# A change to a kernel

A Trainium2 kernel in Tile for eight cores. Each change is traced through the code before it is run; then its result is given, and at the end why.

## The inputs

From the reference program:

~~~python
D_MODEL = 1024
BATCH = 1
SEQ = 512
DEPTH = 2
GRID_W = 64
Q_BLOCK = 128
HEAD_DIM = 64
EPS = 1e-6
A_HEADS = 8
A_KV_HEADS = 2
A_GROUP = A_HEADS // A_KV_HEADS
A_WIDTH = A_HEADS * HEAD_DIM
A_KV_WIDTH = A_KV_HEADS * HEAD_DIM
ROPE_THETA = 10000.0
B_WIDTH = D_MODEL // 2
B_GROUPS = 8
CONV_WIDTH = 31
EVEN_IN = A_WIDTH + 2 * A_KV_WIDTH + 2 * B_WIDTH
EVEN_MIX = A_WIDTH + B_WIDTH
C_HEADS = 8
C_HEAD_DIM = D_MODEL // (2 * C_HEADS)
C_WIDTH = 2 * C_HEADS * C_HEAD_DIM
ODD_IN = 3 * C_WIDTH
REL_BUCKETS = 32
REL_MAX_DIST = 128
MOE_GROUPS = 4
MOE_PER_GROUP = 8
MOE_EXPERTS = MOE_GROUPS * MOE_PER_GROUP
MOE_TOPK = 2
MOE_HIDDEN = 512
MOE_BLOCK = 128
N_EVEN = (DEPTH + 1) // 2
N_ODD = DEPTH // 2
kernel_name = 'hybrid_gqa_conformer_diffattn_hmoe_encoder'
~~~

The reference program's inputs, by name, type and shape, before any split over the cores:

~~~text
x: bfloat16 [1, 512, 1024]
norm_mix: bfloat16 [2, 1024]
norm_ffn: bfloat16 [2, 1024]
norm_final: bfloat16 [1024]
ev_w_in: bfloat16 [1, 1024, 1792]
ev_q_norm: bfloat16 [1, 64]
ev_k_norm: bfloat16 [1, 64]
ev_conv_w: bfloat16 [1, 31, 512]
ev_conv_b: bfloat16 [1, 512]
ev_gn_g: bfloat16 [1, 512]
ev_gn_b: bfloat16 [1, 512]
ev_w_out: bfloat16 [1, 1024, 1024]
od_w_in: bfloat16 [1, 1024, 3072]
od_lam_q1: bfloat16 [1, 64]
od_lam_k1: bfloat16 [1, 64]
od_lam_q2: bfloat16 [1, 64]
od_lam_k2: bfloat16 [1, 64]
od_subln: bfloat16 [1, 128]
od_w_out: bfloat16 [1, 1024, 1024]
rel_bias: bfloat16 [32, 8]
moe_w_group: bfloat16 [2, 1024, 4]
moe_b_group: bfloat16 [2, 4]
moe_w_expert: bfloat16 [2, 1024, 32]
moe_b_expert: bfloat16 [2, 32]
moe_w1: bfloat16 [2, 32, 1024, 512]
moe_w3: bfloat16 [2, 32, 1024, 512]
moe_w2: bfloat16 [2, 32, 512, 1024]
~~~

## The kernel

This version passes the check below. Parts that the changes do not touch are left out, as marked.

~~~python
import math
import numpy as np
import concourse.bass as bass
from concourse import mybir
F32 = mybir.dt.float32
BF = mybir.dt.bfloat16
I32 = mybir.dt.int32
ALU = mybir.AluOpType
ACT = mybir.ActivationFunctionType
AX = mybir.AxisListType
ET = mybir.EngineType
GROUPS = [list(range(8))]
LAM_INIT = 0.8 - 0.6 * math.exp(-0.3)
def input_shard_spec():
    a8 = ("core_a", "core_b", "hbm")
    return {
        "rel_bias": (None, a8),
        "ev_conv_w": (None, None, a8),
        "ev_conv_b": (None, a8),
        "ev_gn_g": (None, a8),
        "ev_gn_b": (None, a8),
    }
def _bucket(rel):
    nb, max_exact = 16, 8
    ret = np.where(rel > 0, nb, 0)
    n = np.abs(rel)
    nf = np.maximum(n, 1).astype(np.float32)
    large = max_exact + (
        np.log(nf / np.float32(max_exact)) / np.float32(math.log(128 / max_exact)) * np.float32(nb - max_exact)
    ).astype(np.int32)
    large = np.minimum(large, nb - 1)
    return ret + np.where(n < max_exact, n, large)
def _constants():
# ... lines 34 to 44 left out
    cf[:, 256:288] = np.tile(64.0 * np.arange(4) + 1, 8)[None, :]
    cf[:, 288:352] = (p[:, None] % 64 == np.arange(64)[None, :]) - 1.0 / 64
    cf[:, 352:368] = np.tile(64 + 128.0 * np.arange(4), 4)[None, :]
# ... lines 48 to 65 left out
def kernel(tc, ins, outs):
    import ml_dtypes
    nc = tc.nc
    ins = {k: v[tuple(slice(None) for _ in v.shape)] for k, v in ins.items()}
    pin = [False]
    class Ordered:
        def __init__(self, eng):
            self.eng = eng
        def __getattr__(self, name):
            f = getattr(self.eng, name)
            if not pin[0] or not callable(f):
                return f
            def call(*a, **k):
                r = f(*a, **k)
                if isinstance(r, bass.BassInstruction):
                    tc.keep_in_program_order(r)
                return r
            return call
    V, S, T, P, D = (Ordered(e) for e in (nc.vector, nc.scalar, nc.tensor, nc.gpsimd, nc.sync))
# ... lines 85 to 90 left out
    bvec_d = nc.dram_tensor("bvec_scratch", [1, 1024], BF)
# ... lines 92 to 94 left out
    with contextlib.ExitStack() as es:
        cpool = es.enter_context(tc.tile_pool(name="consts", bufs=1))
        wpool = es.enter_context(tc.tile_pool(name="weights", bufs=1))
        sp = es.enter_context(tc.tile_pool(name="work", bufs=1))
        sm = es.enter_context(tc.tile_pool(name="small", bufs=1))
        s2p = es.enter_context(tc.tile_pool(name="mid", bufs=2))
        psp = es.enter_context(tc.psum_pool(name="ps", bufs=8))
        def ps(dt=F32):
            return psp.tile([128, 512 if dt == F32 else 1024], dt, tag="ps", name="ps")
        pin[0] = True
        rowa = cpool.tile([8, 128], BF, name="rowa")
        P.dma_start(out=rowa[:], in_=ins["norm_mix"][0:1].rearrange("l (k p) -> (l k) p", p=128))
        rowq = sp.tile([1, 128], BF, name="rowq")
        P.dma_start(out=rowq[:, 0:64], in_=ins["ev_q_norm"])
        P.dma_start(out=rowq[:, 64:128], in_=ins["ev_k_norm"])
        cB = cpool.tile([128, 896], BF, name="cB")
        D.dma_start(out=cB[:], in_=cb_d[:, :])
        win = ins["ev_w_in"][0].rearrange("(k p) n -> p k n", p=128)
        wz = wpool.tile([128, 8, 384], BF, tag="wz", name="wz")
        kvh = pid_sp // 4
        x = ins["x"]
        xf = sp.tile([128, 4, 1024], BF, tag="bigA", name="xf")
# ... lines 117 to 122 left out
        rope = sp.tile([128, 2, 4, 64], F32, tag="f1", name="rope")
        D.dma_start(out=rope[:].rearrange("p a c d -> p (a c d)"), in_=rope_d[:, :])
        cF = cpool.tile([128, 536], F32, name="cF")
# ... lines 126 to 128 left out
        rows = cpool.tile([36, 128], BF, name="rows")
        V.memset(rows[:], 0.0)
        cw2 = cpool.tile([16, 128], BF, name="cw2")
        V.memset(cw2[:], 0.0)
        rowp = sp.tile([1, 72], BF, name="rowp")
        rown = sp.tile([1, 1024], BF, tag="hT", name="rown")
        lamv = cpool.tile([1, 4, 64], BF, name="lamv")
        rbc = cpool.tile([32, 1], BF, name="rbc")
        ohs = sp.tile([32, 1024], BF, tag="oneT", name="ohs")
        wrb = sp.tile([128, 2, 8, 36], BF, tag="xb", name="wrb")
# ... lines 139 to 147 left out
        def after(inst, *deps):
            for d in deps:
                tc.add_manual_dep(inst.ins, d.ins.name,
                                  mybir.DependencyInfo(mybir.DependencyClass.Sync, mybir.DependencyReason.DATA),
                                  reason="dma window")
        chain = []
        def load(which, gate=()):
            for f in which:
                inst = f()
                after(inst, *gate)
                if len(chain) >= 2:
                    after(inst, chain[-2])
                chain.append(inst)
        def moe_tiles():
            return (wpool.tile([128, 4, 8, 512], BF, tag="w1", name="w1"),
                    wpool.tile([128, 4, 8, 512], BF, tag="w3", name="w3"),
                    wpool.tile([128, 4, 4, 1024], BF, tag="w2", name="w2"))
        def moe_loads(l, tiles):
            res = []
            for t, n in zip(tiles, ("moe_w1", "moe_w3", "moe_w2")):
                res.append([
                    (lambda t=t, n=n, g=g: D.dma_start(
                        out=t[:, g],
                        in_=ins[n][l, bass.ds(pid_sp + g * 8, 1)].rearrange("o (k p) n -> p (o k) n", p=128)))
                    for g in range(4)])
            return res
        wout = wpool.tile([128, 8, 1024], BF, tag="wout", name="wout")
# ... lines 175 to 179 left out
        xown = sp.tile([128, 512], BF, name="xown")
# ... lines 181 to 200 left out
        flip = [0]
        def evac(out, in_, scale=None):
            flip[0] ^= 1
            if flip[0]:
                if scale is None:
                    V.tensor_copy(out, in_)
                else:
                    V.tensor_scalar(out, in_, scale, None, ALU.mult)
            else:
                if scale is None:
                    S.copy(out, in_)
                else:
                    S.activation(out, in_, ACT.Copy, scale=scale)
        def rsq(ap):
            n = ap.free_size()
            mh = cF[:, 528:528 + n]
            if len(ap.shape) == 3:
                mh = mh.rearrange("p (a b) -> p a b", a=ap.shape[1])
            P.tensor_tensor(ap, ap, mh, ALU.pow)
        def rstd_of(xt):
            junk = sm.tile([128, 512], BF, name="junk")
            ss = sm.tile([128, 1], F32, name="ss")
            S.activation(junk[:], xt, ACT.Square, accum_out=ss[:])
            pq = ps()
            T.matmul(pq[:, 0:1], lhsT=cF[:, 128:256], rhs=ss[:], start=True, stop=True)
            r = sm.tile([128, 1], F32, name="rstd")
            V.tensor_scalar(r[:], pq[:, 0:1], 1e-6, None, ALU.add)
            rsq(r[:])
            return r
        def normalise(pn, pes, smes, ch):
            rse = s2p.tile([128, 1], F32, name="rse")
            V.reciprocal(rse[:], smes[ch][:])
            V.tensor_scalar(pn[:, ch, :], pes[ch][:], rse[:], None, ALU.mult)
        def exchange(dst, src, **kw):
            with tc.collective(replica_groups=GROUPS, shared_outs=[dst], sems=1) as cc:
                (r,) = cc.sems
                n = cc.remote_dma_broadcast_einops(dst, src, remote_sem=r, **kw)
                cc.wait_inc(r, 16, acquire=[dst])
        def warm(n):
            pw = ps()
            was, pin[0] = pin[0], True
            for _ in range(n):
                T.matmul(pw[:], lhsT=identB, rhs=cB[:, 0:512], start=True, stop=True)
            pin[0] = was
        def residual(pd, xres):
            T.matmul(pd[:], lhsT=identF if xres.dtype == F32 else identB, rhs=xres, start=True, stop=False)
        def out_proj(mix, wt, po, name, hook):
            for r in range(8):
                for dh in range(2):
                    mm = T.matmul(po[dh * 64:(dh + 1) * 64, :], lhsT=mix[:, r, :],
                                  rhs=wt[:, r, dh * 512:(dh + 1) * 512], start=False, stop=(r == 7))
                    if r == 0 and dh == 0:
                        hook(mm)
            xo = sp.tile([128, 512], F32, tag=name, name=name)
            V.tensor_copy(xo[:], po[:])
            return xo
        first_y = [None]
        def moe(l, x1, px1, weights, name, hook, extra=None):
# ... lines 259 to 263 left out
            xT = sp.tile([128, 4, 2, 2, 64], F32, tag="f2", name="xT")
# ... lines 265 to 267 left out
            msg = sp.tile([128, 512], BF, tag="msg", name="msg")
# ... lines 269 to 274 left out
            lg = sm.tile([128, 36], F32, name="lg")
            V.scalar_tensor_tensor(lg[:], plg[:, 0:36], r[:], gbc[:, l * 36:l * 36 + 36], ALU.mult, ALU.add)
            gm = sm.tile([128, 1], F32, name="gm")
            V.reduce_max(gm[:], lg[:, 0:4], axis=AX.X)
            oh = sm.tile([128, 4], F32, name="oh")
            V.tensor_scalar(oh[:], lg[:, 0:4], gm[:], 1.0, ALU.is_ge, ALU.subtract)
            em = sm.tile([128, 32], F32, name="em")
            V.scalar_tensor_tensor(em[:].rearrange("p (g i) -> p g i", g=4),
                                   oh[:].unsqueeze(2).to_broadcast([128, 4, 8]), 1e30,
                                   lg[:, 4:36].rearrange("p (g i) -> p g i", g=4), ALU.mult, ALU.add)
            m8 = sm.tile([128, 8], F32, name="m8")
            V.max(m8[:], em[:])
            nm = sm.tile([128, 2], F32, name="nm")
            V.tensor_scalar(nm[:, 0:1], m8[:, 0:1], -1.0, None, ALU.mult)
            V.tensor_scalar(nm[:, 1:2], gm[:], -1.0, None, ALU.mult)
            ee = sm.tile([128, 32], F32, name="ee")
            S.activation(ee[:], em[:], ACT.Exp, bias=nm[:, 0:1])
            ge = sm.tile([128, 4], F32, name="ge")
            gs = sm.tile([128, 1], F32, name="gs")
            S.activation(ge[:], lg[:, 0:4], ACT.Exp, bias=nm[:, 1:2], accum_out=gs[:])
            ex = sm.tile([128, 32], F32, name="ex")
            den = sm.tile([128, 1], F32, name="den")
            V.scalar_tensor_tensor(ex[:], em[:], m8[:, 1:2], ee[:], ALU.is_ge, ALU.mult, accum_out=den[:])
            dg = sm.tile([128, 1], F32, name="dg")
            V.tensor_tensor(dg[:], den[:], gs[:], ALU.mult)
            rd = sm.tile([128, 1], F32, name="rd")
            V.reciprocal(rd[:], dg[:])
            gmsg = sm.tile([128, 32], BF, name="gmsg")
            V.tensor_scalar(gmsg[:], ex[:], rd[:], None, ALU.mult)
            ev = sp.tile([128, 8, 512], BF, tag="bigB", name="ev")
            gev = sm.tile([128, 8, 32], BF, name="gev")
            with tc.collective(replica_groups=GROUPS, shared_outs=[ev[:], gev[:]], sems=2) as cc:
                ra, rb = cc.sems
                cc.remote_dma_broadcast_einops(ev[:], msg[:], remote_sem=ra, repeat="R p f -> S p R f")
                cc.remote_dma_broadcast_einops(gev[:], gmsg[:], remote_sem=rb, repeat="R p f -> S p R f")
                cc.wait_inc(rb, 16, acquire=[gev[:]])
                cc.wait_inc(ra, 16, acquire=[ev[:]])
            warm(12)
            if extra is not None:
                extra()
            gl = sm.tile([128, 8, 4], F32, name="gl")
# ... lines 316 to 318 left out
            M = sm.tile([128, 9, 4], BF, name="M")
            V.memset(M[:, 8, :], 0.0)
            V.tensor_scalar(M[:, 0:8, :], gl[:], 0.0, None, ALU.is_gt)
            gt = sm.tile([128, 8], BF, name="gt")
# ... lines 323 to 325 left out
            pv = pp[:, 0:36].rearrange("p (r e) -> p r e", e=4)
            T.matmul(pv, lhsT=cB[0:64, 512:640], rhs=M[0:64], start=True, stop=False)
            for R in range(8):
                T.matmul(pv[:, R + 1:9, :], lhsT=cB[0:64, 640:768],
                         rhs=M[0:64, R, :].unsqueeze(1).to_broadcast([64, 8 - R, 4]),
                         start=False, stop=(R == 7))
            rk = sm.tile([128, 9, 4], F32, name="rk")
            V.tensor_copy(rk[:], pv)
            t1 = sm.tile([128, 8, 4], F32, name="t1")
            V.scalar_tensor_tensor(t1[:], rk[:, 0:8, :], 64.0, M[:, 0:8, :], ALU.is_lt, ALU.mult)
            t2 = sm.tile([128, 8, 4], F32, name="t2")
            V.tensor_tensor(t2[:], rk[:, 0:8, :], cF[:, 256:288].rearrange("p (r e) -> p r e", e=4), ALU.add)
            t3 = sm.tile([128, 8, 4], F32, name="t3")
            V.tensor_tensor(t3[:], t1[:], t2[:], ALU.mult)
            slot = sm.tile([128, 8], F32, name="slot")
            V.reduce_sum(slot[:], t3[:], axis=AX.X)
            oneh = sp.tile([128, 8, 256], BF, tag="oneh", name="oneh")
            for R in range(8):
                V.tensor_scalar(oneh[:, R, :], cB[:, 256:512], slot[:, R:R + 1], None, ALU.is_equal)
            nr4 = sm.tile([128, 4, 4], F32, name="nr4")
            V.tensor_tensor(nr4[:], rk[:, 8, :].unsqueeze(2).to_broadcast([128, 4, 4]),
                            cF[:, 352:368].rearrange("p (e k) -> p e k", e=4), ALU.is_gt)
            nr = sm.tile([128, 4], F32, name="nr")
            V.reduce_sum(nr[:], nr4[:], axis=AX.X)
            cum = sm.tile([128, 5], F32, name="cum")
            V.memset(cum[:, 0:1], 0.0)
            for e in range(4):
                V.tensor_tensor(cum[:, e + 1:e + 2], cum[:, e:e + 1], nr[:, e:e + 1], ALU.add)
            bs = sm.tile([128, 4], F32, name="bs")
            V.tensor_scalar(bs[:], cum[:, 0:4], 128.0, -63.0, ALU.mult, ALU.add)
            o1 = sm.tile([128, 8, 4], F32, name="o1")
            V.scalar_tensor_tensor(o1[:], rk[:, 0:8, :], 64.0, M[:, 0:8, :], ALU.is_ge, ALU.mult)
            o2 = sm.tile([128, 8, 4], F32, name="o2")
            V.tensor_tensor(o2[:], rk[:, 0:8, :], bs[:].unsqueeze(1).to_broadcast([128, 8, 4]), ALU.add)
            V.tensor_tensor(o2[:], o2[:], o1[:], ALU.mult)
            ovs = sm.tile([128, 8], F32, name="ovs")
            V.reduce_sum(ovs[:], o2[:], axis=AX.X)
            ej = sm.tile([1, 8, 4], F32, name="ej")
            V.tensor_tensor(ej[:], cum[0:1, 1:5].unsqueeze(1).to_broadcast([1, 8, 4]),
                            cF[0:1, 368:400].rearrange("p (j e) -> p j e", e=4), ALU.is_le)
            ejs = sm.tile([1, 9], F32, name="ejs")
            V.reduce_sum(ejs[:, 0:8], ej[:], axis=AX.X)
            V.tensor_copy(ejs[:, 8:9], cum[0:1, 4:5])
            eji = sm.tile([1, 9], I32, name="eji")
            V.tensor_copy(eji[:], ejs[:])
            def gather(oh_t, n, xg):
                for c in range(4):
                    pgs = [ps(), ps()]
                    for R in range(8):
                        for dh in range(2):
                            h = slice(dh * 64, dh * 64 + 64)
                            T.matmul(pgs[dh][:, 0:n], lhsT=ev[h, R, c * 128:(c + 1) * 128], rhs=oh_t[h, R, :],
                                     start=(R == 0), stop=(R == 7))
                    for dh in range(2):
                        k = dh * 4 + c
                        evac(xg[:, k, :], pgs[dh][:, 0:n], scale=cols[:, 16 + l * 8 + k:17 + l * 8 + k])
            xg = sp.tile([128, 8, 256], BF, tag="xg", name="xg")
            gather(oneh, 256, xg)
            oneT = sp.tile([128, 2, 512], BF, tag="oneT", name="oneT")
            gsl = sm.tile([128, 2], F32, name="gsl")
            pgs_ = ps()
            for sc in range(2):
                po = ps(BF)
                for R in range(8):
                    T.transpose(po[:, R * 64:(R + 1) * 64], oneh[0:64, R, sc * 128:(sc + 1) * 128], identB[0:64, 0:64])
                evac(oneT[:, sc, :], po[:, 0:512])
                for R in range(8):
                    T.matmul(pgs_[:, sc:sc + 1], lhsT=oneh[0:64, R, sc * 128:(sc + 1) * 128], rhs=gt[0:64, R:R + 1],
                             start=(R == 0), stop=(R == 7))
            V.tensor_copy(gsl[:], pgs_[:, 0:2])
            def act_pair(hT, p1, p3, n):
                for o in range(0, n, 256):
                    q = slice(o, o + 256)
                    th = s2p.tile([128, 256], F32, tag="pe0", name="th")
                    S.activation(th[:], p1[:, q], ACT.Tanh, scale=0.5)
                    sg = s2p.tile([128, 256], F32, tag="pe1", name="sg")
                    V.scalar_tensor_tensor(sg[:], th[:], 1.0, p1[:, q], ALU.add, ALU.mult)
                    V.scalar_tensor_tensor(hT[:, q], sg[:], 0.5, p3[:, q], ALU.mult, ALU.mult)
            hT = sp.tile([128, 4, 4, 64], BF, tag="hT", name="hT")
            for e in range(4):
                ph = ps()
                for j, w in enumerate((w1, w3)):
                    for m in range(4):
                        for k in range(8):
                            T.matmul(ph[:, (j * 4 + m) * 64:(j * 4 + m + 1) * 64],
                                     lhsT=w[:, e, k, m * 128:(m + 1) * 128], rhs=xg[:, k, e * 64:(e + 1) * 64],
                                     start=(k == 0), stop=(k == 7))
                act_pair(hT[:, e].rearrange("p m s -> p (m s)"), ph[:, 0:256], ph[:, 256:512], 256)
            ysl = sp.tile([128, 2, 1024], BF, tag="ysl", name="ysl")
            for pr_ in range(2):
                for dh in range(2):
                    py = ps()
                    for m in range(4):
                        for q in range(2):
                            T.matmul(py[q * 64:(q + 1) * 64, :], lhsT=hT[:, pr_ * 2 + q, m, :],
                                     rhs=w2[:, pr_ * 2 + q, m, dh * 512:(dh + 1) * 512],
                                     start=(m == 0), stop=(m == 3))
                    evac(ysl[:, pr_, dh * 512:(dh + 1) * 512], py[:], scale=gsl[:, pr_:pr_ + 1])
            ysrc = sp.tile([128, 8, 512], BF, tag="bigA", name="ysrc")
            for s in range(8):
                pc_ = ps()
                for sc in range(2):
                    for dh in range(2):
                        T.matmul(pc_[dh * 64:(dh + 1) * 64, :], lhsT=oneT[:, sc, s * 64:(s + 1) * 64],
                                 rhs=ysl[:, sc, dh * 512:(dh + 1) * 512], start=(sc == 0), stop=(sc == 1))
                evac(ysrc[:, s, :], pc_[:])
            nrv = nc.values_load(eji[0:1, 8:9], min_val=0, max_val=8,
                                 skip_runtime_bounds_check_because="a core has at most 512 tokens over 4 experts")
            with tc.For_i(0, nrv, 1) as j:
                ee_ = nc.values_load(eji[0:1, bass.ds(j, 1)], engines=(ET.PE,), min_val=0, max_val=3,
                                     skip_runtime_bounds_check_because="expert index of a counted round")
                oho = sp.tile([128, 8, 128], BF, tag="oneh", name="oho")
                for R in range(8):
                    V.tensor_scalar(oho[:, R, :], cB[:, 256:384], ovs[:, R:R + 1], None, ALU.is_equal)
                V.tensor_scalar(ovs[:], ovs[:], -128.0, None, ALU.add)
                xo = sp.tile([128, 8, 128], BF, tag="xg", name="xo")
                gather(oho, 128, xo)
                ooT = sp.tile([128, 512], BF, tag="oneT", name="ooT")
                po = ps(BF)
                pgo = ps()
                for R in range(8):
                    T.transpose(po[:, R * 64:(R + 1) * 64], oho[0:64, R, :], identB[0:64, 0:64])
                evac(ooT[:], po[:, 0:512])
                for R in range(8):
                    T.matmul(pgo[:, 0:1], lhsT=oho[0:64, R, :], rhs=gt[0:64, R:R + 1], start=(R == 0), stop=(R == 7))
                gso = sm.tile([128, 1], F32, name="gso")
                V.tensor_copy(gso[:], pgo[:, 0:1])
                pht = [ps(), ps()]
                for jj, w in enumerate((w1, w3)):
                    for m in range(4):
                        for k in range(8):
                            T.matmul(pht[jj][:, m * 128:(m + 1) * 128],
                                     lhsT=w[:, bass.ds(ee_, 1), k, m * 128:(m + 1) * 128].rearrange("p o n -> p (o n)"),
                                     rhs=xo[:, k, :], start=(k == 0), stop=(k == 7))
                ho = sp.tile([128, 4, 128], BF, tag="hT", name="ho")
                act_pair(ho[:].rearrange("p m s -> p (m s)"), pht[0][:], pht[1][:], 512)
                yo = sp.tile([128, 1024], BF, tag="ysl", name="yo")
                for dh in range(2):
                    py = ps()
                    for m in range(4):
                        T.matmul(py[:], lhsT=ho[:, m, :],
                                 rhs=w2[:, bass.ds(ee_, 1), m, dh * 512:(dh + 1) * 512].rearrange("p o n -> p (o n)"),
                                 start=(m == 0), stop=(m == 3))
                    evac(yo[:, dh * 512:(dh + 1) * 512], py[:], scale=gso[:])
                for s in range(8):
                    pc_ = ps()
                    for dh in range(2):
                        T.matmul(pc_[dh * 64:(dh + 1) * 64, :], lhsT=ooT[:, s * 64:(s + 1) * 64],
                                 rhs=yo[:, dh * 512:(dh + 1) * 512], start=True, stop=True)
                    V.tensor_tensor(ysrc[:, s, :], ysrc[:, s, :], pc_[:], ALU.add)
            yrec = sp.tile([128, 8, 512], BF, tag="bigB", name="yrec")
            exchange(yrec[:], ysrc[:], rearrange="R p S f -> S p R f")
            psu = ps()
            residual(psu, x1[:])
            warm(12)
            for R in range(8):
                mm = T.matmul(psu[:], lhsT=identB, rhs=yrec[:, R, :], start=False, stop=(R == 7))
                if R == 0:
                    first_y[0] = mm
            return psu
        pin[0] = True
        pa = ps(BF)
        T.transpose(pa[:, 0:8], rowa[:], identB[0:8, 0:8])
        colA = cpool.tile([128, 8], F32, name="colA")
        V.tensor_copy(colA[:], pa[:, 0:8])
        pr = ps()
        T.matmul(pr[:, 0:128], lhsT=cB[0:1, 640:768], rhs=rowq[:], start=True, stop=True)
        gqk = cpool.tile([128, 128], F32, name="gqk")
        V.tensor_copy(gqk[:], pr[:, 0:128])
        wlo = sp.tile([128, 8, 128], BF, tag="xg", name="wlo")
        whi = sp.tile([128, 8, 320], BF, tag="oneh", name="whi")
        for k in range(8):
            S.activation(whi[:, k, 0:128], wz[:, k, 0:128], ACT.Copy, scale=colA[:, k:k + 1])
            V.scalar_tensor_tensor(wlo[:, k, :], wz[:, k, 0:128], colA[:, k:k + 1], whi[:, k, 0:128],
                                   ALU.mult, ALU.subtract)
        ss4 = sm.tile([128, 4], F32, name="ss4")
        junk4 = sp.tile([128, 1024], BF, tag="ysl", name="junk4")
        def square_x(ch):
            S.activation(junk4[:], xf[:, ch, :], ACT.Square, accum_out=ss4[:, ch:ch + 1])
        hT0 = sp.tile([128, 8, 512], BF, tag="bigB", name="hT0")
        for k in range(8):
# ... lines 507 to 509 left out
            if k == 7:
                S.copy(hT0[:, k, :], px[:, 0:512])
            else:
                V.tensor_copy(hT0[:, k, :], px[:, 0:512])
            if k in (1, 3, 5):
# ... lines 515 to 517 left out
        rg = cpool.tile([128, 4, 2, 64], F32, tag="rg", name="rg")
        rs = cpool.tile([128, 4, 2, 64], F32, name="rs")
# ... lines 520 to 533 left out
        for ch in range(4):
# ... lines 535 to 542 left out
        wcol = cpool.tile([128, 16], F32, name="wcol")
        V.tensor_scalar(wcol[:], pw_[:, 0:16], 0.5, None, ALU.mult)
        convw = cpool.tile([128, 16, 64], BF, tag="cw", name="convw")
# ... lines 546 to 552 left out
        rs4 = sm.tile([128, 4], F32, name="rs4")
        V.tensor_scalar(rs4[:], ss4[:], 1.0 / 1024, 1e-6, ALU.mult, ALU.add)
        ep4 = sm.tile([128, 4], F32, name="ep4")
        V.tensor_scalar(ep4[:], rs4[:], 1e-6, None, ALU.mult)
        rsq(rs4[:])
        prx = ps()
        for ch in range(4):
            T.matmul(prx[:, ch * 128:(ch + 1) * 128], lhsT=rs4[:, ch:ch + 1].to_broadcast([128, 128]), rhs=identF,
                     start=True, stop=True)
        warm(6)
        mixs = sp.tile([128, 512], BF, tag="mixs", name="mixs")
        hp = sp.tile([128, 544], BF, name="hp")
        P.memset(hp[:], 0.0)
        qk = sp.tile([128, 4, 5, 64], BF, tag="ysl", name="qk")
        vt = sp.tile([128, 4, 64], BF, name="vt")
        zs = [pz[:, 0:384].rearrange("p (c a d) -> p c a d", c=2, a=3) for pz in pzs]
        st = []
        def rope_a(g):
            z, c0 = zs[g], g * 2
            sq = sm.tile([128, 2, 2, 64], F32, tag="sq%d" % g, name="sq")
            S.activation(sq[:], z[:, :, 0:2, :], ACT.Square)
            s2 = sm.tile([128, 2, 2], F32, tag="s2%d" % g, name="s2")
            V.reduce_sum(s2[:], sq[:], axis=AX.X)
            rq = sm.tile([128, 2, 2], F32, tag="rq%d" % g, name="rq")
            V.scalar_tensor_tensor(rq[:], s2[:], 1.0 / 64, ep4[:, c0:c0 + 2].unsqueeze(2).to_broadcast([128, 2, 2]),
                                   ALU.mult, ALU.add)
            rsq(rq[:])
            st.append((sq, rq))
        def rope_b(g):
            z, c0 = zs[g], g * 2
            ta = sm.tile([128, 2, 2, 64], F32, tag="ta%d" % g, name="ta")
            V.tensor_tensor(ta[:], z[:, :, 0:2, :], rg[:, c0:c0 + 2], ALU.mult)
            tb = st[g][0]
            for c in range(2):
# ... lines 587 to 589 left out
                for s in range(2):
                    V.tensor_tensor(tv[:, :, s, :], zz[:, :, 1 - s, :], sv[:, :, s, :], ALU.mult)
            V.tensor_tensor(ta[:], ta[:], tb[:], ALU.add)
            return ta
        def rope_c(g, ta, between=None):
            c0 = g * 2
            V.tensor_tensor(ta[:], ta[:], st[g][1][:].unsqueeze(3).to_broadcast([128, 2, 2, 64]), ALU.mult)
            for (o, i) in ((0, 0), (2, 1)):
                S.copy(qk[:, c0:c0 + 2, o, :], ta[:, :, i, :])
            if between is not None:
                between()
            V.tensor_tensor(qk[:, c0:c0 + 2, 1:5:3, :], ta[:], qk[:, c0:c0 + 2, 0:3:2, :], ALU.subtract)
            S.copy(qk[:, c0:c0 + 2, 3, :], ta[:, :, 1, :])
        def vcopy(g):
            for c in range(2):
                S.activation(vt[:, g * 2 + c, :], zs[g][:, c, 2, :], ACT.Copy, scale=rs4[:, g * 2 + c:g * 2 + c + 1])
        qT = sp.tile([128, 3, 512], BF, tag="qkT", name="qT")
        def qk_transpose(g):
            for a in (1, 0, 2):
                m = 128 if a < 2 else 64
                px = ps(BF)
                for c in range(2):
                    T.transpose(px[0:m, c * 128:(c + 1) * 128],
                                qk[:, g * 2 + c, 2 * a:min(2 * a + 2, 5), :].rearrange("p a d -> p (a d)"), identB)
                (S.copy if a == 1 else V.tensor_copy)(qT[0:m, a, g * 256:(g + 1) * 256], px[0:m, 0:256])
        rope_a(0)
        t0_ = rope_b(0)
        rope_a(1)
        cols = cpool.tile([128, 36], F32, name="cols")
        V.tensor_copy(cols[:], pt[:, 0:36])
        gnh = cpool.tile([128, 2], F32, name="gnh")
# ... lines 621 to 623 left out
        agc = sp.tile([128, 512], F32, tag="f3", name="agc")
        S.copy(agc[:], pag[:])
        rx = sp.tile([128, 512], F32, tag="f2", name="rx")
        S.copy(rx[:], prx[:])
        P.tensor_tensor(agc[:], agc[:], rx[:], ALU.mult)
        vcopy(0)
        qk_transpose(0)
        warm(4)
        thg = sp.tile([64, 512], F32, tag="f1", name="thg")
        S.activation(thg[:], agc[64:128, :], ACT.Tanh, scale=0.5)
        def conv_in():
            V.scalar_tensor_tensor(hp[0:64, 15:527], thg[:], 1.0, agc[0:64, :], ALU.add, ALU.mult)
            P.tensor_copy(hp[64:128, 14:526], hp[0:64, 15:527])
        rope_c(1, t1_, conv_in)
        qk_transpose(1)
        vcopy(1)
        pc = ps()
        T.matmul(pc[64:128, 0:1], lhsT=cF[64:128, 288:352], rhs=cols[64:128, 35:36], start=True, stop=True)
        pT = sp.tile([128, 4, 512], BF, tag="xg", name="pT")
        pn = sp.tile([128, 4, 512], BF, tag="oneh", name="pn")
        pSs = []
        for ch in range(4):
            pS = ps()
            T.matmul(pS[:], lhsT=qT[:, 0, ch * 128:(ch + 1) * 128], rhs=qT[:, 1, :], start=True, stop=False)
            T.matmul(pS[:], lhsT=qT[0:64, 0, ch * 128:(ch + 1) * 128], rhs=qT[0:64, 2, :], start=False, stop=True)
            pSs.append(pS)
        H = slice(64, 128)
        cbc = cpool.tile([128, 1], F32, name="cbc")
        V.tensor_copy(cbc[64:128, :], pc[64:128, 0:1])
        H = slice(64, 128)
        pcv = ps()
        for j in range(16):
            T.matmul(pcv[H, :], lhsT=convw[:, j, :], rhs=hp[:, 2 * j:2 * j + 512], start=(j == 0), stop=(j == 15))
        po = ps()
        def attend(ch, eng):
            px = ps(BF)
            for kc in range(4):
                T.transpose(px[:, kc * 128:(kc + 1) * 128], pn[:, ch, kc * 128:(kc + 1) * 128], identB)
            eng(pT[:, ch, :], px[:, 0:512])
            for kc in range(4):
                T.matmul(po[0:64, ch * 128:(ch + 1) * 128], lhsT=vt[:, kc, :], rhs=pT[:, ch, kc * 128:(kc + 1) * 128],
                         start=(kc == 0), stop=(kc == 3))
        pes, smes = [], []
        hc = sp.tile([128, 512], F32, tag="f2", name="hc")
        sqc = sp.tile([128, 512], BF, tag="sqc", name="sqc")
        rcv = sm.tile([128, 4], F32, name="rcv")
        pvr = ps()
        prb = ps()
        for ch in range(5):
            if ch < 4:
                mx = s2p.tile([128, 1], F32, name="mx")
                V.reduce_max(mx[:], pSs[ch][:], axis=AX.X)
                nmx = s2p.tile([128, 1], F32, name="nmx")
                V.tensor_scalar(nmx[:], mx[:], -0.125, None, ALU.mult)
                pe = s2p.tile([128, 512], BF, tag="pe0", name="pe")
                sme = s2p.tile([128, 1], F32, name="sme")
                S.activation(pe[:], pSs[ch][:], ACT.Exp, bias=nmx[:], scale=0.125, accum_out=sme[:])
                pes.append(pe)
                smes.append(sme)
            if ch == 3:
                S.activation(sqc[H, :], pcv[H, :], ACT.Square, bias=cbc[H, :])
                for c in range(4):
                    T.matmul(pvr[:, c:c + 1], lhsT=sqc[H, c * 128:(c + 1) * 128], rhs=cB[H, 768:769],
                             start=True, stop=True)
            if ch:
                normalise(pn, pes, smes, ch - 1)
            if ch == 4:
                V.tensor_scalar(rcv[:], pvr[:, 0:4], 1e-5, None, ALU.add)
                rsq(rcv[:])
                S.activation(hc[H, :], pcv[H, :], ACT.Identity, bias=cbc[H, :])
            if ch:
                attend(ch - 1, V.tensor_copy if ch == 4 else S.copy)
        for ch in range(4):
            T.matmul(prb[H, ch * 128:(ch + 1) * 128], lhsT=rcv[:, ch:ch + 1].to_broadcast([128, 64]), rhs=identF,
                     start=True, stop=True)
        rv = sp.tile([128, 512], F32, tag="f3", name="rv")
        V.scalar_tensor_tensor(hc[H, :], hc[H, :], gnh[H, 0:1], prb[H, :], ALU.mult, ALU.mult)
        S.activation(rv[H, :], hc[H, :], ACT.Tanh, bias=gnh[H, 1:2])
        V.tensor_scalar(hc[H, :], hc[H, :], gnh[H, 1:2], None, ALU.add)
        S.copy(mixs[0:64, :], po[0:64, :])
        V.scalar_tensor_tensor(mixs[H, :], rv[H, :], 1.0, hc[H, :], ALU.add, ALU.mult)
        po_ = ps()
        residual(po_, xown[:])
        warm(12)
        pin[0] = False
        mix = sp.tile([128, 8, 64], BF, tag="mix", name="mix")
        exchange(mix[:], mixs[:].rearrange("p (s t) -> p s t", s=8), rearrange="R p S t -> S p R t")
        gbc = cpool.tile([128, 72], F32, name="gbc")
        pr2 = ps()
        T.matmul(pr2[:, 0:72], lhsT=cB[0:1, 640:768], rhs=rowp[:], start=True, stop=True)
        V.tensor_copy(gbc[:], pr2[:, 0:72])
        wr = cpool.tile([128, 2, 8, 36], F32, name="wr")
# ... lines 716 to 718 left out
        def w1hook(mm):
            load([l1_[3], l3_[3]], gate=(mm,))
        def w2hook(mm):
            load(l2_
                 + [lambda i=i: D.dma_start(out=wod[:, :, i * 128:(i + 1) * 128],
                                            in_=wodd[:, :, bass.ds(pid_sp * 128 + i * 1024, 128)]) for i in range(3)]
                 , gate=(mm,))
        late = {}
        def late_constants():
            bv = sp.tile([1, 1024], BF, tag="qkT", name="bv")
            for i in range(2):
                pb = ps()
                T.matmul(pb[0:1, :], lhsT=rbc[:], rhs=ohs[:, i * 512:(i + 1) * 512], start=True, stop=True)
                S.copy(bv[:, i * 512:(i + 1) * 512], pb[0:1, :])
            P.dma_start(out=bvec_d[:, :], in_=bv[:])
            lp = sm.tile([1, 2, 64], F32, name="lp")
            V.tensor_tensor(lp[:], lamv[:, 0:4:2, :], lamv[:, 1:4:2, :], ALU.mult)
            ls = sm.tile([1, 2], F32, name="ls")
            V.reduce_sum(ls[:], lp[:], axis=AX.X)
            le = sm.tile([1, 2], F32, name="le")
            S.activation(le[:], ls[:], ACT.Exp)
            nl = sm.tile([1, 1], F32, name="nl")
            V.scalar_tensor_tensor(nl[:], le[:, 1:2], -LAM_INIT, le[:, 0:1], ALU.add, ALU.subtract)
            pl = ps()
            T.matmul(pl[:, 0:1], lhsT=cF[0:1, 400:528], rhs=nl[:], start=True, stop=True)
            nlam = cpool.tile([128, 1], F32, name="nlam")
            V.tensor_copy(nlam[:], pl[:, 0:1])
            gfin = cpool.tile([128, 512], F32, tag="rg", name="gfin")
            pg = ps()
            for dh in range(2):
                T.matmul(pg[dh * 64:(dh + 1) * 64, :], lhsT=cB[0:1, 640:704],
                         rhs=rown[:, dh * 512:512 + dh * 512], start=True, stop=True)
            S.copy(gfin[:], pg[:])
            toep = cpool.tile([128, 896], BF, tag="cw", name="toep")
            bsrc = bvec_d[:, :]
            P.dma_start(out=toep[:], in_=bass.AP(bsrc.tensor, 0, [[1, 128], [1, 896]]))
            late.update(toep=toep, nlam=nlam, gfin=gfin)
        x1 = out_proj(mix, wout, po_, "x1", w1hook)
        wod = wpool.tile([128, 8, 384], BF, tag="wz", name="wod")
        wodd = ins["od_w_in"][0].rearrange("(k p) n -> p k n", p=128)
        wout1 = wpool.tile([128, 8, 1024], BF, tag="wout", name="wout1")
        px2 = moe(0, x1, po_, moe_w, "x2", w2hook, late_constants)
        moe_w1 = moe_tiles()
        m1_, m3_, m2_ = moe_loads(1, moe_w1)
        x2 = sp.tile([128, 512], F32, tag="x2", name="x2")
# ... lines 764 to 768 left out
        xb = sp.tile([128, 512], BF, tag="xb", name="xb")
# ... lines 770 to 773 left out
        hsrc = sp.tile([128, 4, 2, 64], BF, name="hsrc")
# ... lines 775 to 777 left out
        hall = sp.tile([128, 8, 512], BF, tag="bigA", name="hall")
        exchange(hall[:], hsrc[:].rearrange("p c h t -> p (c h t)"), repeat="R p f -> S p R f")
        h5 = hall[:].rearrange("p r (k t) -> p r k t", k=8)
        def wk(k, i):
            c, dh = k // 2, k % 2
            return wod[:, dh * 4 + c, i * 128:(i + 1) * 128]
        pin[0] = True
        warm(12)
        qkT = sp.tile([128, 2, 512], BF, tag="qkT", name="qkT")
        for i in range(2):
            pz = ps()
            for k in range(8):
                mm = T.matmul(pz[:].rearrange("p (r t) -> p r t", r=8), lhsT=wk(k, i), rhs=h5[:, :, k, :],
                              start=(k == 0), stop=(k == 7))
                if i == 0 and k == 0:
                    load([m1_[0], m3_[0], m1_[1], m3_[1], m1_[2], m3_[2], m1_[3]], gate=(mm,))
            (S.copy if i == 0 else V.tensor_copy)(qkT[:, i, :], pz[:])
        pSs = {}
        def scores(ch):
            pSs[ch] = [ps(), ps()]
            for c in range(2):
                h = slice(c * 64, c * 64 + 64)
                T.matmul(pSs[ch][c][:], lhsT=qkT[h, 0, ch * 128:(ch + 1) * 128], rhs=qkT[h, 1, :],
                         start=True, stop=False)
            for c in range(2):
                T.matmul(pSs[ch][c][:], lhsT=cB[:, 128:256], rhs=late["toep"][:, 384 - 128 * ch:896 - 128 * ch],
                         start=False, stop=True)
        scores(0)
        scores(1)
        vd = sp.tile([128, 4, 128], BF, name="vd")
        pvv = ps()
        for c4 in range(4):
            for k in range(8):
                for q in range(2):
                    T.matmul(pvv[q * 64:(q + 1) * 64, c4 * 128:(c4 + 1) * 128], lhsT=h5[:, c4 * 2 + q, k, :],
                             rhs=wk(k, 2), start=(k == 0), stop=(k == 7))
        pT = sp.tile([128, 4, 512], BF, tag="xg", name="pT1")
        pn = sp.tile([128, 4, 512], BF, tag="oneh", name="pn1")
        on = sp.tile([128, 4, 128], BF, tag="sqc", name="on")
        sqj = sp.tile([128, 128], F32, tag="f3", name="sqj")
        mixs1 = sp.tile([128, 512], BF, tag="mixs", name="mixs1")
        w4 = {}
        scal = sm.tile([128, 64], F32, name="scal")
        def small(key):
            w4[key] = scal[:, len(w4):len(w4) + 1]
            return w4[key]
        def maxes(ch):
            for c in range(2):
                V.reduce_max(small(("mx", ch, c)), pSs[ch][c][:], axis=AX.X)
            for c in range(2):
                V.tensor_scalar(small(("nm", ch, c)), w4["mx", ch, c], -0.125, None, ALU.mult)
        pes = {}
        def expo(ch, c):
            pes[ch, c] = s2p.tile([128, 512], BF, tag="pe%d" % c, name="pe")
            S.activation(pes[ch, c][:], pSs[ch][c][:], ACT.Exp, bias=w4["nm", ch, c], scale=0.125,
                         accum_out=small(("se", ch, c)))
        def ratio(ch):
            V.reciprocal(small(("re", ch, 1)), w4["se", ch, 1])
            V.scalar_tensor_tensor(small(("ra", ch, 1)), w4["re", ch, 1], late["nlam"][:], w4["se", ch, 0],
                                   ALU.mult, ALU.mult)
            V.reciprocal(small(("re", ch, 0)), w4["se", ch, 0])
        def combine(ch):
            S.activation(pes[ch, 1][:], pes[ch, 1][:], ACT.Copy, scale=w4["ra", ch, 1])
            (V if ch == 3 else P).tensor_tensor(pn[:, ch, :], pes[ch, 0][:], pes[ch, 1][:], ALU.add)
        def attend1(ch, eng):
            px = ps(BF)
            for kc in range(4):
                T.transpose(px[:, kc * 128:(kc + 1) * 128], pn[:, ch, kc * 128:(kc + 1) * 128], identB)
            eng(pT[:, ch, :], px[:, 0:512])
            for kc in range(4):
                T.matmul(poo[:, ch * 128:(ch + 1) * 128], lhsT=pT[:, ch, kc * 128:(kc + 1) * 128], rhs=vd[:, kc, :],
                         start=(kc == 0), stop=(kc == 3))
        def subln(ch):
            o = poo[:, ch * 128:(ch + 1) * 128]
            S.activation(sqj[:], o, ACT.Square, scale=w4["re", ch, 0], accum_out=small(("ss", ch, 0)))
            V.tensor_scalar(small(("sv", ch, 0)), w4["ss", ch, 0], 1.0 / 128, 1e-5, ALU.mult, ALU.add)
            rsq(w4["sv", ch, 0])
        def subln2(ch):
            o = poo[:, ch * 128:(ch + 1) * 128]
            V.tensor_scalar(on[:, ch, :], o, w4["sv", ch, 0], w4["re", ch, 0], ALU.mult, ALU.mult)
            T.transpose(pot[:, ch * 128:(ch + 1) * 128], on[:, ch, :], identB)
        maxes(0)
        expo(0, 0)
        expo(0, 1)
        S.copy(vd[:].rearrange("p c d -> p (c d)"), pvv[:])
        scores(2)
        maxes(1)
        ratio(0)
        expo(1, 0)
        combine(0)
        expo(1, 1)
        maxes(2)
        ratio(1)
        scores(3)
        poo = ps()
        attend1(0, V.tensor_copy)
        expo(2, 0)
        combine(1)
        expo(2, 1)
        maxes(3)
        ratio(2)
        attend1(1, V.tensor_copy)
        subln(0)
        expo(3, 0)
        combine(2)
        expo(3, 1)
        pot = ps(BF)
        subln2(0)
        subln(1)
        ratio(3)
        combine(3)
        attend1(2, S.copy)
        subln2(1)
        subln(2)
        attend1(3, V.tensor_copy)
        subln2(2)
        subln(3)
        subln2(3)
        V.tensor_scalar(mixs1[:], pot[:, 0:512], cols[:, 32:33], 1.0 - LAM_INIT, ALU.mult, ALU.mult)
        po1 = ps()
        residual(po1, x2[:])
        warm(8)
        pin[0] = False
        mix1 = sp.tile([128, 8, 64], BF, tag="mix", name="mix1")
        exchange(mix1[:], mixs1[:].rearrange("p (s t) -> p s t", s=8), rearrange="R p S t -> S p R t")
        x3 = out_proj(mix1, wout1, po1, "x1", lambda mm: load([m3_[3], m2_[0]], gate=(mm,)))
        px4 = moe(1, x3, po1, moe_w1, "x2", lambda mm: load(m2_[1:], gate=(mm,)))
        r = rstd_of(px4[:])
        fo = sp.tile([128, 512], BF, tag="xb", name="fo")
        V.scalar_tensor_tensor(fo[:], px4[:], r[:], late["gfin"][:], ALU.mult, ALU.mult)
        fall = sp.tile([128, 8, 512], BF, tag="bigA", name="fall")
# ... lines 909 to 913 left out
~~~

## The check

Each version is built for the chip and then run in the instruction-level simulator with its race detector on. The run must end, and the outputs must be finite and agree with the reference within bounds. A version can fail by a data race, a semaphore race, a deadlock, NaN or inf, wrong values, a read of memory that it has not written, or a refusal by the build. The simulator fills memory that was never written with NaN and refuses most reads of bytes that still belong to an earlier tile. Tile gives a tile its slot at its first write; tiles of one tag take their slots in the order in which the code first writes them, while other ready work may be reordered; a deadlock over slots is found when the kernel is built.

## Change 1, to the kernel above

~~~diff
--- before.py
+++ after.py
@@ -429,6 +429,8 @@
                         T.matmul(pc_[dh * 64:(dh + 1) * 64, :], lhsT=oneT[:, sc, s * 64:(s + 1) * 64],
                                  rhs=ysl[:, sc, dh * 512:(dh + 1) * 512], start=(sc == 0), stop=(sc == 1))
                 evac(ysrc[:, s, :], pc_[:])
+            psu = ps()
+            residual(psu, x1[:])
             nrv = nc.values_load(eji[0:1, 8:9], min_val=0, max_val=8,
                                  skip_runtime_bounds_check_because="a core has at most 512 tokens over 4 experts")
             with tc.For_i(0, nrv, 1) as j:
@@ -475,9 +477,6 @@
                     V.tensor_tensor(ysrc[:, s, :], ysrc[:, s, :], pc_[:], ALU.add)
             yrec = sp.tile([128, 8, 512], BF, tag="bigB", name="yrec")
             exchange(yrec[:], ysrc[:], rearrange="R p S f -> S p R f")
-            psu = ps()
-            residual(psu, x1[:])
-            warm(12)
             for R in range(8):
                 mm = T.matmul(psu[:], lhsT=identB, rhs=yrec[:, R, :], start=False, stop=(R == 7))
                 if R == 0:
@@ -680,19 +679,18 @@
                 S.activation(pe[:], pSs[ch][:], ACT.Exp, bias=nmx[:], scale=0.125, accum_out=sme[:])
                 pes.append(pe)
                 smes.append(sme)
-            if ch == 3:
-                S.activation(sqc[H, :], pcv[H, :], ACT.Square, bias=cbc[H, :])
-                for c in range(4):
-                    T.matmul(pvr[:, c:c + 1], lhsT=sqc[H, c * 128:(c + 1) * 128], rhs=cB[H, 768:769],
-                             start=True, stop=True)
             if ch:
                 normalise(pn, pes, smes, ch - 1)
-            if ch == 4:
-                V.tensor_scalar(rcv[:], pvr[:, 0:4], 1e-5, None, ALU.add)
-                rsq(rcv[:])
-                S.activation(hc[H, :], pcv[H, :], ACT.Identity, bias=cbc[H, :])
-            if ch:
-                attend(ch - 1, V.tensor_copy if ch == 4 else S.copy)
+        S.activation(sqc[H, :], pcv[H, :], ACT.Square, bias=cbc[H, :])
+        attend(0, V.tensor_copy)
+        for c in range(4):
+            T.matmul(pvr[:, c:c + 1], lhsT=sqc[H, c * 128:(c + 1) * 128], rhs=cB[H, 768:769], start=True, stop=True)
+        V.tensor_scalar(rcv[:], pvr[:, 0:4], 1e-5, None, ALU.add)
+        rsq(rcv[:])
+        attend(1, S.copy)
+        S.activation(hc[H, :], pcv[H, :], ACT.Identity, bias=cbc[H, :])
+        attend(2, V.tensor_copy)
+        attend(3, V.tensor_copy)
         for ch in range(4):
             T.matmul(prb[H, ch * 128:(ch + 1) * 128], lhsT=rcv[:, ch:ch + 1].to_broadcast([128, 64]), rhs=identF,
                      start=True, stop=True)
@@ -804,6 +802,7 @@
                          start=False, stop=True)
         scores(0)
         scores(1)
+        scores(2)
         vd = sp.tile([128, 4, 128], BF, name="vd")
         pvv = ps()
         for c4 in range(4):
@@ -837,7 +836,7 @@
                                    ALU.mult, ALU.mult)
             V.reciprocal(small(("re", ch, 0)), w4["se", ch, 0])
         def combine(ch):
-            S.activation(pes[ch, 1][:], pes[ch, 1][:], ACT.Copy, scale=w4["ra", ch, 1])
+            V.tensor_scalar(pes[ch, 1][:], pes[ch, 1][:], w4["ra", ch, 1], None, ALU.mult)
             (V if ch == 3 else P).tensor_tensor(pn[:, ch, :], pes[ch, 0][:], pes[ch, 1][:], ALU.add)
         def attend1(ch, eng):
             px = ps(BF)
@@ -859,39 +858,38 @@
         maxes(0)
         expo(0, 0)
         expo(0, 1)
-        S.copy(vd[:].rearrange("p c d -> p (c d)"), pvv[:])
-        scores(2)
         maxes(1)
         ratio(0)
+        combine(0)
         expo(1, 0)
-        combine(0)
         expo(1, 1)
+        S.copy(vd[:].rearrange("p c d -> p (c d)"), pvv[:])
         maxes(2)
         ratio(1)
+        combine(1)
+        poo = ps()
+        expo(2, 0)
+        expo(2, 1)
+        attend1(0, S.copy)
         scores(3)
-        poo = ps()
-        attend1(0, V.tensor_copy)
-        expo(2, 0)
-        combine(1)
-        expo(2, 1)
         maxes(3)
         ratio(2)
+        combine(2)
         attend1(1, V.tensor_copy)
+        expo(3, 0)
+        expo(3, 1)
         subln(0)
-        expo(3, 0)
-        combine(2)
-        expo(3, 1)
-        pot = ps(BF)
-        subln2(0)
+        attend1(2, S.copy)
         subln(1)
         ratio(3)
         combine(3)
-        attend1(2, S.copy)
+        pot = ps(BF)
+        subln2(0)
         subln2(1)
+        attend1(3, V.tensor_copy)
         subln(2)
-        attend1(3, V.tensor_copy)
+        subln(3)
         subln2(2)
-        subln(3)
         subln2(3)
         V.tensor_scalar(mixs1[:], pot[:, 0:512], cols[:, 32:33], 1.0 - LAM_INIT, ALU.mult, ALU.mult)
         po1 = ps()
~~~

### Trace

1. Hunks in order.
 - Hunk 1 (`moe`): `psu = ps()` and `residual(psu, x1[:])` now stand before `nc.values_load` and the `For_i`. Touches tag "ps" (8 PSUM slots) and `x1`.
 - Hunk 2 (`moe`): the old `psu`, `residual` and `warm(12)` after `exchange(yrec...)` go.
 - Hunk 3 (layer 0): the Square, `pvr`, `rcv`, `hc` and `attend` calls leave the `ch` loop and follow it. Touches `sqc`, `pvr`, `rcv`, `hc`, `po`, `pT`, `pn` and "pe0".
 - Hunk 4: `scores(2)` goes before `pvv`.
 - Hunk 5: in `combine`, the ACT Copy with scale becomes `V.tensor_scalar(..., w4["ra", ch, 1], None, ALU.mult)`, in place on `pes[ch, 1]`.
 - Hunk 6: a new order of `expo`, `combine`, `attend1`, `scores(3)`, `subln`, `subln2`, `poo` and `pot`. Touches "ps", "pe0", "pe1", `scal`, `on` and `sqj`.

2. Hunk 1, accumulation. `residual` issues one matmul with `start=True, stop=False` into all of `psu`, and after the loop `T.matmul(psu[:], lhsT=identB, rhs=yrec[:, R, :], start=False, stop=(R == 7))` adds eight more. Does a loop matmul with `start=True` clear the written bits of `psu`? The PSUM page of the Trainium skill confines the clear to the 2 KiB bank that holds the output. `ps()` gives tiles of one full bank (512 fp32, or 1024 bf16), and `psu` keeps its slot until its last reader, after `moe` returns it. The bodies of `gather`, `po`, `pgo`, `pht`, `py` and `pc_` therefore go to other banks. The bits of `psu` survive zero trips, one trip or eight, and R=0 adds onto x1.

3. Hunk 1, slots. Can holding one of eight slots across the loop starve it? In one trip: `gather` takes two `pgs` for each c, freed by two `evac`. Then `po` and `pgo` are live together, the first freed by `evac(ooT...)` and the second by the `gso` copy. `pht` takes two until `act_pair` has read them. `py` and `pc_` take one at a time. The largest simultaneous need is a few tiles and seven slots remain. No loop tile waits for a reader of `psu`, since these stand outside the loop, and each loop tile has its reader inside the trip. The trip can always go on.

4. Hunk 1, inputs. `x1` is the `xo` of `out_proj`, written by `V.tensor_copy(xo[:], po[:])` before `moe` is called. It has tag "x1" with no new writer until `x3`. The inner `xo` inside the loop is another Python name in `moe` with tag "xg". The parameter `x1` is not rebound in the printed lines; lines 259 to 274 are partly left out, and the old call read `x1` later still. The residual operand is right.

5. Hunk 2. What went with `warm(12)`? Its matmuls write a tile that nobody reads and read only `cB`. `exchange` still has `cc.wait_inc(r, 16, acquire=[dst])`, so the reads of `yrec` stay ordered behind the arrival. The nine matmuls all write `psu`, whose write-after-write order Tile tracks, so the `start=True` one stays first. Only PE warmth is lost.

6. Hunk 3, the loop by hand. ch=0: max, nmx, `pe` slot 0, `sme` slot 0. ch=1: `pe` slot 1, then `normalise(0)` reads slot 0. ch=2: `pe` takes slot 0, released by `normalise(0)`, which stands earlier; then `normalise(1)`. ch=3: slot 1, then `normalise(2)`. ch=4: only `normalise(3)`. "sme" follows the same two-slot pattern. Every `pn[:, ch, :]` is written before `attend(0)`, and nothing in the loop waits on an `attend`.

7. Hunk 3, PSUM count. After the scores: four `pS` and `pcv`, five slots; `pc` was freed by the `cbc` copy. The four exps free the `pS` tiles. `attend(0)` takes `px` and first writes `po`; then comes `pvr`; `attend(1)` to `attend(3)` take `px` in turn; finally `prb`. Even with the `pS` still held, `pcv` + `po` + `px` would make seven, and `pvr` eight. Their releases depend on exps and maxes already issued, so no cycle appears.

8. Hunk 3, orders across engines. On PE: `attend(0)`, the `pvr` matmuls, `attend(1)`. The `pvr` matmuls wait for `sqc`, which ACT writes right after the exps; ACT needs only `pcv` and `cbc` for that, both issued earlier on PE and DVE. DVE copies `pT[:, 0]` before reading `pvr`, and PE issues those matmuls without waiting for any later DVE work. ACT then runs the `attend(1)` copy and the Identity. The chain closes forwards. `hc` (tag "f2") first waits for `rx`, last read by the GpSimd multiply into `agc`, long before. `rcv` has its pow on GpSimd in SBUF and is complete before `prb` reads it.

9. Hunk 4. `scores(0)`, `(1)` and `(2)` hold six banks and `pvv` the seventh. Could an older tile fill more than the last slot? The two `pz` are freed by the `qkT` copies on which the scores themselves depend. `px2` is last used around the left-out lines 764 to 768; if it were still held, the count would be eight, still within the pool. After that `expo(0, *)` frees two. `late["toep"][:, 128:640]` for ch=2 lies in 896 columns.

10. Hunk 5, legality. The operands are SBUF bf16 tiles and a `[128,1]` fp32 pointer scalar. The VectorE page warns about overlapping in-place operands in two-port modes, where the source is shifted; here input and output coincide element for element, so each port reads an element before it writes that same element. All operands start at partition 0, so no quadrant mismatch arises. The product is rounded to bf16 as before.

11. Hunk 6, keys and producers. `combine(0)` follows `ratio(0)`, which follows `expo(0, *)`; likewise for 1, 2 and 3. `maxes(3)` follows `scores(3)`. `subln(ch)` needs `re` from `ratio(ch)` and the columns from `attend1(ch)`: `subln(0)` after `attend1(0)`, `subln(1)` after `attend1(1)`, `subln(2)` after `attend1(2)` and `ratio(2)`, `subln(3)` after `attend1(3)` and `ratio(3)`. Each `subln2` follows its `subln`. `scal` gets 11 columns for each ch, 44 of 64, each key once. `vd` is copied before `attend1(0)`; `poo` and `pot` are bound before their closures run.

12. Hunk 6, "pe0"/"pe1" with two slots. `expo(2, 0)` wants the slot of `pes[0, 0]`, last read by `combine(0)`, earlier in code. `expo(3, *)` wants those of `pes[1, *]`, last read by `combine(1)`, also earlier. No exp waits on a later instruction.

13. Hunk 6, PE and PSUM. `attend1(0)` takes `px` and `poo` while only `pSs[1]`, `pSs[2]` or `pvv` may linger, and all their readers are already issued. `scores(3)` then takes two, and `pot` one later. ACT's order is exps of 2, then the `pT` copy of 0, then exps of 3: the transposes behind that copy need `combine(0)`, not exps of 3. `subln` reads `poo` while `attend1` writes other columns of that bank; can these collide? Tile serialises two engines on one bank of a tensor, and a later `start=True` clears bits, not the finished data.

14. Forecast. The riskiest new access is `psu` open across the dynamic loop; it closes with its own full bank and the `start=False` matmuls after the loop. The early `scores(2)` closes at seven banks plus at most one. No fault was found, so a pass is expected.

Verdict before the run: it passes the check (chance of passing: 87 in 100).

### Result

The version deadlocked.

~~~text
concourse.bass_interp.DeadlockException: Deadlock detected!
Tile yrec_1578 (needed by I-1579, InstRemoteDMABroadcastHostgenTriggerAnt from kernel.py::235) is waiting for a slot of tag 'bigB' of pool 'work' (bufs=1); all of that tag's slots are held by ev_710.
Tile ps_1354 (needed by I-1328, BassTileLoopBlock from kernel.py::436) is waiting for a slot of tag 'ps' (without tag= or offset=, a tile's tag is its name) of pool 'ps' (bufs=8); only 1 of that tag's slots is held (by ps_1319), but this control-flow block can't start until as many are free as its body uses.
If the tiles on a line above must be live at the same time, raise bufs= for their tag or give some of them another tag.
Core 0, ins I-1581, InstRemoteDMABroadcastHostgenTriggerAnt from kernel.py::237 deadlocked waiting for instruction I-1553, InstTensorTensor from kernel.py::477 to complete in instruction I-1581
Core 0, ins I-1581, InstRemoteDMABroadcastHostgenTriggerAnt from kernel.py::237 deadlocked waiting for instruction I-1561, InstTensorTensor from kernel.py::477 to complete in instruction I-1581
Core 0, ins I-1581, InstRemoteDMABroadcastHostgenTriggerAnt from kernel.py::237 deadlocked waiting for instruction I-1579, InstRemoteDMABroadcastHostgenTriggerAnt from kernel.py::235 to complete in instruction I-1581
Core 0, ins I-1581, InstRemoteDMABroadcastHostgenTriggerAnt from kernel.py:
~~~

## Trying a fix

The message says that `ps_1354`, needed by the loop block at kernel.py::436, waits although only one "ps" slot is held, by `ps_1319`: the block starts only when as many slots are free as its body uses. So the body claims all eight; `gather` alone makes two tiles for each of four c. The added `psu = ps()` and `residual(psu, x1[:])` before `For_i` hold the eighth, and psu's last readers stand after the loop, a cycle. Step 3 counted tiles live together, not the block's claim. The `yrec_1578` line follows: `ev_710` is still to be read by `gather` in the blocked loop. The last line is cut. A repair must write psu first behind the loop; PSUM has no ninth bank. Before `exchange(yrec...)` keeps the residual ahead of the exchange.

~~~diff
--- before.py
+++ after.py
@@ -430,6 +430,4 @@
                                  rhs=ysl[:, sc, dh * 512:(dh + 1) * 512], start=(sc == 0), stop=(sc == 1))
                 evac(ysrc[:, s, :], pc_[:])
-            psu = ps()
-            residual(psu, x1[:])
             nrv = nc.values_load(eji[0:1, 8:9], min_val=0, max_val=8,
                                  skip_runtime_bounds_check_because="a core has at most 512 tokens over 4 experts")
@@ -476,4 +474,6 @@
                                  rhs=yo[:, dh * 512:(dh + 1) * 512], start=True, stop=True)
                     V.tensor_tensor(ysrc[:, s, :], ysrc[:, s, :], pc_[:], ALU.add)
+            psu = ps()
+            residual(psu, x1[:])
             yrec = sp.tile([128, 8, 512], BF, tag="bigB", name="yrec")
             exchange(yrec[:], ysrc[:], rearrange="R p S f -> S p R f")
~~~

With psu first written after the loop's tiles, no tile made before the block needs a reader behind it, so all eight slots can come free, and then ev and yrec follow. The nine matmuls into psu keep their order. The remaining risk is a fault in the reordered attention that the deadlock hid; there the count reaches seven banks after `pvv`, at most eight with a lingering tile, and every release stands earlier in the code. A pass is likely. Chance of passing: 88 in 100.

The patched version passed the check.

The run confirms that first writing `psu` after the loop ends the deadlock and that no second fault stood behind it; the patched version was not run on a chip. The patch cures the fault but gives up the residual ahead of the loop. "A repair must write psu first behind the loop" is too strong: a body that reuses banks of tiles made before the block could also do. The forecast's "no tile" holds for "ps" only: `ysrc` and `x1` are read behind the block. Its count of at most eight in the attention rests in part on lines 764 to 768, which are left out.

## Why change 1 failed

The build's message gives the deciding rule: a control-flow block can't start until as many slots of a tag are free as the tiles made in its body use. The body makes 22 "ps" tiles a trip, and the passing kernel starts it with at most eight slots free; seven were not enough. The kernel before the change was protected because `psu` was first written after the loop, so none of its slots depended on work behind the block.

On a chip. The build stops while the instructions are being ordered, so no program exists and nothing reaches a chip.

The trace in hindsight. Step 3 went wrong. It asked the right question, whether holding one slot could starve the loop, and answered with the largest number of tiles live at once: "a few tiles and seven slots remain". It assumed that the loop needs free slots only one by one as its tiles are written. Its remark, "No loop tile waits for a reader of `psu`, since these stand outside the loop", points at the danger: readers after the loop cannot run while the block waits to start.

The printed code shows `bufs=8`, the `ps()` calls of the body, and a tile written before `For_i` and last used after it. Step 14 named `psu` as the riskiest access but closed it on banks and written bits, not on slots. Step 2's argument about bits is sound but never came into play.

To carry over. When a change makes a tile live across a control-flow block such as a `For_i`, compare the slots left in its tag with those the body claims as a block, not with the peak of live tiles inside it. Then check whether that tile's release depends on work after the block.
